# A change to a kernel

A Trainium2 kernel in raw Bass. Each change is traced through the code before it is run; then its result is given, and at the end why.

## The inputs

From the reference program:

~~~python
D_MODEL = 1024
BATCH = 1
SEQ = 256
DEPTH = 1
D_MIX = 512
N_BRANCH = 3
GLA_HEADS = 4
GLA_DK = 64
GLA_DV = 128
GLA_RANK = 16
GLA_TAU = 16.0
GLA_CHUNK = 64
POOL_WINDOWS = (2, 4, 8, 16)
POOL_GROUPS = 4
POOL_GC = D_MIX // POOL_GROUPS
MOBA_HEADS = 8
MOBA_DH = D_MIX // MOBA_HEADS
MOBA_BLOCK = 256
MOBA_TOPK = 3
MOBA_QBLOCK = 128
D_FF = -(-8 * D_MODEL // (3 * 256)) * 256
EPS = 1e-6
NEG = -1e30
IN_SIZES = (GLA_HEADS * GLA_DK, GLA_HEADS * GLA_DK, GLA_HEADS * GLA_DV, GLA_RANK,
            GLA_HEADS * GLA_DV, D_MIX, D_MIX, D_MIX, D_MIX, N_BRANCH * D_MODEL)
D_IN = sum(IN_SIZES)
CHUNK = 64
NEG_BIG = -1e30
HG_HEADS = 8
HG_DK = 128
HG_DV = 128
HG_QK = HG_HEADS * HG_DK
HG_W = HG_HEADS * HG_DV
ML_HEADS = 4
ML_DQK = 128
ML_DV = 256
ML_CONV = 4
ML_QK = ML_HEADS * ML_DQK
ML_W = ML_HEADS * ML_DV
MB_HEADS = 16
MB_P = 64
MB_GROUPS = 4
MB_N = 128
MB_CONV = 4
MB_W = MB_HEADS * MB_P
MB_CONV_DIM = MB_W + 2 * MB_GROUPS * MB_N
D_FF_2 = 2816
FFN_CONV = 3
def setup_inputs(seed=0):
    out = dict(first_inputs(seed))
    for name, value in second_inputs(seed + 1).items():
        if name != "x":
            out[name + "_2"] = value
    return out
def setup_inputs(seed=0):
    import zlib
    import numpy as np
    out = dict(_drawn_inputs(seed))
    spreads = {}
    factors = {'hg_norm_g_2': 7.161,
     'ml_conv_b_2': 8.0,
     'ml_norm_g_2': 7.109,
     'mb_conv_b_2': 6.664,
     'mb_d_2': 4.949,
     'mb_norm_g_2': 3.735,
     'ffn_conv_b_2': 6.475,
     'norm2_g_2': 5.228}
    for name, (base, spread) in spreads.items():
        noise = np.random.default_rng([zlib.crc32(name.encode()), seed]).standard_normal(out[name].shape)
        drawn = base * np.exp(spread * noise) if base else spread * noise
        out[name] = jnp.asarray(drawn.astype(out[name].dtype))
    for name, factor in factors.items():
        out[name] = (out[name] * factor).astype(out[name].dtype)
    return out
~~~

## The kernel

This version passes the check below. Parts that the changes do not touch are left out, as marked.

~~~python
import concourse.bass as bass
from concourse import mybir
from contextlib import ExitStack
import numpy as np
F32 = mybir.dt.float32
F32R = mybir.dt.float32r
I32 = mybir.dt.int32
ACT = mybir.ActivationFunctionType
ALU = mybir.AluOpType
AX = mybir.AxisListType
T = 256
D = 1024
KT = D // 128
FF = 2816
FT = FF // 128
PW = 2048
EPS = 1e-6
NEG = -1e30
RING = 3
LEVELS = [128, 64, 32, 16, 8, 4, 2, 1]
GQ, GK, GR, GV = 0, 2, 4, 8
MQ, MK, MV = 12, 16, 20
PU, GATE1 = 24, 28
HQ, HFG, HI, HG, HK = 0, 8, 16, 24, 48
LQ, LK, LV, LO = 32, 36, 40, 24
XS, XB, XC, XZ = 0, 8, 12, 16
GATE2 = [32, 40, 32]
SQ = 40
POST_GAIN = {1: 32, 3: 32, 6: 12}
MASKS = 52
ROWS_W = 48
OUT = 0
POOL_TILES = 53
# ... lines 34 to 46 left out
SSD_ORDER = [(what, _order[:n].count(what)) for n, what in enumerate(_order)]
LAST_O = _order.rindex("o")
# ... lines 49 to 68 left out
NPAIRS = FFN2 + NF
PAIR = dict(enumerate(PAIRS1)) | {BLK2 + n: s for n, s in enumerate(PAIRS2)}
W_GLA, W_MOBA, W_BRANCH, W_OUT = (6, 8), (14, 12), (26, 6), (32, 4)
W_START = (0, 6)
# ... lines 73 to 75 left out
def taken(p):
    who = {"copy": "act_taken", "tanh": "act_taken", "copyA": "act_taken", "none": None}.get(PAIR[p][1], "dve_taken")
    act = ("copy", "tanh", "copyA")
    return who, sum((PAIR[x][1] in act) == (who == "act_taken") for x in PAIR if x <= p and PAIR[x][1] != "none")
COLS = {}
# ... lines 81 to 87 left out
NCOLS = _n
CIDENT, CLEVEL = 0, 128
CPAST = CLEVEL + 8 * 128
CHEAD, CINV = CPAST + 384, CPAST + 415
CSEL = CINV + 64
NCONST = CSEL + 20
# ... lines 94 to 111 left out
def causal_mask():
    s, t = np.arange(128)[:, None], np.arange(128)[None, :]
    return np.where(s <= t, 0.0, NEG).astype(np.float32)
def build(nc, *arrays):
    with ExitStack() as ctx:
        program(nc, ctx, *arrays)
def program(nc, ctx, stream, xt, cols, consts, masks, g1w, g2w, poolw, rows_w, rows, gains, out):
    def sb(name, shape, dt=F32):
        return ctx.enter_context(nc.sbuf_tensor(name, shape, dt))
    sems = {}
    def S(name):
        if name not in sems:
            sems[name] = ctx.enter_context(nc.semaphore(name))
        return sems[name]
# ... lines 126 to 128 left out
    X = sb("X", [128, 2, D])
    HF = sb("HF", [128, KT, T])
    XH = sb("XH", [128, KT, T], F32R)
    XL = sb("XL", [128, KT, T], F32R)
    y_at = nc.sbuf_base
    Y = sb("Y", [128, 32, T], F32R)
    U = nc.alloc_sbuf_tensor_at("U", [128, 16, T], F32, offset=y_at + 16 * T * 4)
    P = sb("P", [128, POOL_TILES, T])
    C = sb("C", [128, NCONST])
    CR = sb("CR", [128, 276], F32R)
    PC = sb("PC", [128, NCOLS])
    G1W = sb("G1W", [128, KT * 16])
    RW = sb("RW", [68, 8])
    SC = sb("SC", [128, 128])
    R = sb("R", [36, 7 * T])
    RF = sb("RF", [128, 384], F32R)
    SM = R[0:16, 0:3 * T]
    LR = R[32:36, 0:6 * T].rearrange("p (a t) -> p a t", a=6)
    DR = R[0:16, 3 * T:7 * T].rearrange("p (a t) -> p a t", a=4)
    G2W, PLW = U[0:16, 4:5, :].rearrange("p a t -> p (a t)"), U[:, 6:8, :].rearrange("p a t -> p (a t)")
    pp = [ctx.enter_context(nc.psum_tensor(f"pp{i}", [128, 512], F32)) for i in range(RING)]
    pm = ctx.enter_context(nc.psum_tensor("pm", [128, 5 * 512], F32))
# ... lines 151 to 153 left out
    ident = C[:, CIDENT:CIDENT + 128]
    def col(name, i=0):
        return PC[:, COLS[name] + i:COLS[name] + i + 1]
    CHUNKS = [(0, 0), (0, 1), (1, 0), (1, 1)]
    def scaled(h, c):
        return P[:, OUT + 4 * h + 2 * c:OUT + 4 * h + 2 * c + 2, :].rearrange("p a t -> p (a t)")
    def chunk(h, c):
        return X[:, h, c * 512:c * 512 + 512]
    block = ctx.enter_context(nc.Block())
    @block.sync
    def _(sp):
        def load(p, slot):
            src = stream[p] if isinstance(p, int) else stream[bass.ds(p, 1), :, :].rearrange("a p n -> p (a n)")
            sp.dma_start(raw[:, slot, :], src).then_inc(arrived[slot], 16)
        for h in range(2):
            sp.dma_start(X[:, h, :], xt[:, h, :]).then_inc(S(f"x_loaded{h}"), 16)
        sp.dma_start(C[:, 0:CLEVEL], consts[:, 0:CLEVEL]).then_inc(S("consts_loaded"), 16)
        sp.dma_start(PC[:, :], cols).then_inc(S("cols_loaded"), 16)
        for p in range(RING):
            load(p, p)
        sp.dma_start(C[:, CLEVEL:], consts[:, CLEVEL:]).then_inc(S("tables_loaded"), 16)
        sp.dma_start(P[:, MASKS, 0:128], masks).then_inc(S("masks_loaded"), 16)
        for name, dst, src in (("G1W", G1W, g1w), ("G2W", G2W, g2w), ("PLW", PLW, poolw), ("RW", RW, rows)):
            sp.dma_start(dst[:, :], src).then_inc(S(f"loaded_{name}"), 16)
        whole = (NPAIRS - RING) // RING
        with sp.Fori(1, 1 + whole) as i:
            for slot in range(RING):
                sp.wait_ge(lo_ready, i * RING + (slot + 1 - RING))
                load(i * RING + slot, slot)
        for p in range(RING * (1 + whole), NPAIRS):
            sp.wait_ge(lo_ready, p - RING + 1)
            load(p, p % RING)
        for n, (h, c) in enumerate(CHUNKS):
            sp.wait_ge(S("result_ready"), n + 1)
            sp.dma_start(out[:, h, c * 512:c * 512 + 512], scaled(h, c)).then_inc(S("result_stored"), 16)
        sp.wait_ge(S("result_stored"), 64)
    def bank(n):
        return pm[:, n * 512:(n + 1) * 512]
    def split_hi(act, p, slot, turn):
        act.wait_ge(arrived[slot], turn * 16 + 16)
        if not isinstance(p, int) or p >= RING:
            act.wait_ge(pair_done, p - (RING - 1))
        act.activation(whi[:, slot, :], raw[:, slot, :], ACT.Copy).then_inc(hi_ready, 1)
    def split_lo(dve, p, slot):
        dve.wait_ge(hi_ready, p + 1)
        if not isinstance(p, int) or p >= RING:
            dve.wait_ge(pair_done, p - (RING - 1))
        dve.tensor_tensor(wlo[:, slot, :], raw[:, slot, :], whi[:, slot, :].bitcast(F32), ALU.subtract).then_inc(lo_ready, 1)
    def three_passes(pe, dst, lhs, rhs, first, last, **kw):
        for n, (a, b) in enumerate(((lhs[0], rhs[0]), (lhs[0], rhs[1]), (lhs[1], rhs[0]))):
            done = pe.matmul(dst, a, b, start=first and n == 0, stop=last and n == 2, **kw)
        return done
    def first_pair(pe, slot, rewrite):
        for need, passes in (("x_hi", ((whi, XH), (wlo, XH))), ("x_lo", ((whi, XL),))):
            for k in range(KT):
                if k % 2 == 0:
                    pe.wait_ge(S(need), 4 * rewrite + k // 2 + 1)
                for half in range(2):
                    at = k * 256 + half * 128
                    for w, x in passes:
                        done = pe.matmul(pp[slot][:, half * 256:half * 256 + 256], w[:, slot, at:at + 128], x[:, k, :],
                                         start=need == "x_hi" and k == 0 and half == 0 and w is whi,
                                         stop=need == "x_lo" and k == KT - 1, skip_group_check=True)
        done.then_inc(pair_done, 1)
# ... lines 218 to 251 left out
    def out_pair(pe, p, slot, n, rewrite):
# ... lines 253 to 258 left out
        order = [(kq, h) for kq in range(4) for h in range(2)] if kh == 0 else [(kq, h) for h in range(2) for kq in range(4)]
# ... lines 260 to 267 left out
        done.then_inc(pair_done, 1)
    def token_passes(pe, dst, slot, k, h, at, first, last):
        t = slice(h * 128, h * 128 + 128)
        pe.matmul(dst, XH[:, k, t], whi[:, slot, at:at + 512], start=first, stop=False, skip_group_check=True)
        pe.matmul(dst, XH[:, k, t], wlo[:, slot, at:at + 512], start=False, stop=False, skip_group_check=True)
        return pe.matmul(dst, XL[:, k, t], whi[:, slot, at:at + 512], start=False, stop=last, skip_group_check=True)
    def evac_act(act, p, spec):
# ... lines 275 to 278 left out
        if kind == "copy":
            act.activation(P[:, at:at + 2, :], ps[:, :].rearrange("p (a t) -> p a t", a=2), ACT.Copy,
                           scale=arg).then_inc(S("act_taken"), 1)
        elif kind == "tanh":
            act.activation(P[:, at:at + 2, :], ps[:, :].rearrange("p (a t) -> p a t", a=2), ACT.Tanh,
                           scale=arg).then_inc(S("act_taken"), 1)
        elif kind == "copyA":
            act.activation(P[:, at:at + arg + 1:arg, :], ps[:, :].rearrange("p (a t) -> p a t", a=2),
                           ACT.Copy).then_inc(S("act_taken"), 1)
        elif kind == "conv":
            for h in range(2):
                act.activation(P[:, at + h, :], ps[:, h * 256:h * 256 + 256], ACT.Identity,
                               bias=col("conv_b", arg + h), scale=col("conv_w", 72 + arg + h)).then_inc(conv_started, 1)
    dve_count = {"conv": 0}
    def evac_dve(dve, p, spec):
# ... lines 294 to 314 left out
        elif kind == "mix2":
# ... lines 316 to 318 left out
            dst = HF[:, 2 * at:2 * at + 2, :] if arg == 0 else P[:, g:g + 2, :]
            dve.scalar_tensor_tensor(dst, P[:, g:g + 2, :], 1.0, flat, ALU.add, ALU.mult).then_inc(S("dve_taken"), 1)
            if arg:
                dve.wait_ge(*own)
# ... lines 323 to 349 left out
    def wait_evac(eng, p, of=("act_taken", "dve_taken")):
        found = {}
        for x in PAIR:
            if x <= p and taken(x)[0]:
                who, n = taken(x)
                found[who] = n
        for who, n in found.items():
            if who in of:
                eng.wait_ge(S(who), n)
    chains = {}
    def mark(eng, ins):
        name = "chain_" + chains["names"][id(eng)]
        chains[name] = chains.get(name, 0) + 1
        ins.then_inc(S(name), 1)
        return chains[name]
    def settled(eng, n):
        eng.wait_ge(S("chain_" + chains["names"][id(eng)]), n)
    def link(eng, ins):
        settled(eng, mark(eng, ins))
    class Stream:
        def __init__(self, eng, who):
            self.eng, self.who, self.p = eng, who, 0
            chains.setdefault("names", {})[id(eng)] = who
        def start(self):
            for p in range(2):
                if self.who == "act":
                    split_hi(self.eng, p, p, 0)
                elif self.who == "dve":
                    split_lo(self.eng, p, p)
        def ahead(self, p):
            if p + 2 < NPAIRS:
                if self.who == "act":
                    split_hi(self.eng, p + 2, (p + 2) % RING, (p + 2) // RING)
                elif self.who == "dve":
                    split_lo(self.eng, p + 2, (p + 2) % RING)
        def evac(self, p):
            if p in PAIR:
                if self.who == "act":
                    evac_act(self.eng, p, PAIR[p])
                elif self.who == "dve":
                    evac_dve(self.eng, p, PAIR[p])
        def go(self, n=1):
            for _ in range(n):
                p = self.p
                if p >= self.stop:
                    return
                if self.who == "pe" and PAIR[p][0] == "T":
                    out_pair(self.eng, p, p % RING, PAIR[p][2], self.rewrite)
                elif self.who == "pe":
                    if p - RING in PAIR:
                        who, n = taken(p - RING)
                        self.eng.wait_ge(S(who), n)
                    pair_matmuls(self.eng, p, p % RING, PAIR[p][0], self.rewrite)
                    self.rewrite = None
                else:
                    self.ahead(p)
                    if p > self.first:
                        self.evac(p - 1)
                self.p += 1
        def window(self, first, n, rewrite=None):
            assert self.p == first, (self.p, first)
            self.first, self.stop, self.rewrite = first, first + n, rewrite
        def finish(self):
            self.go(self.stop - self.p)
            if self.who != "pe":
                self.evac(self.stop - 1)
    def acc(h, c):
        return bank(3 + h - 2 * c)
    ORDER_OUT = [(0, 0), (1, 0), (0, 1), (1, 1)]
    ORDER_DOWN = CHUNKS
    def wait_acc(eng, use, n):
        last = (FFN1, BLK2, FFN2, NPAIRS)[use]
        if use in (0, 2):
            if n % 2:
                eng.wait_ge(pair_done, last if n == 3 else last - 1)
            else:
                eng.wait_ge(S("acc_done"), (0, 2, 5, 7)[use] + n // 2 + 1)
        elif n == 3:
            eng.wait_ge(pair_done, last)
        else:
            eng.wait_ge(S("acc_done"), (0, 2, 5, 7)[use] + n + 1)
    def stat(n, i):
        at = 88 + 10 * (n % 3) + i
        return SC[:, at:at + 1]
    def norm_act(act, n, use=None, loaded=False, updated=None):
        order = CHUNKS if use is None else (ORDER_OUT if use in (0, 2) else ORDER_DOWN)
        for i, (h, c) in enumerate(order):
            if use is not None:
                wait_acc(act, use, i)
            elif loaded:
                act.wait_ge(S(f"x_loaded{h}"), 16)
            else:
                act.wait_ge(S("x_updated"), updated + i + 1)
            if i >= 2:
                act.wait_ge(S("norm_partial"), 4 * n + i - 1)
            act.activation(P[:, SQ + 2 * (i % 2):SQ + 2 + 2 * (i % 2), :].rearrange("p a t -> p (a t)"), acc(h, c) if use is not None else chunk(h, c),
                           ACT.Square, accum_out=stat(n, 2 * h + c)).then_inc(S("norm_partial"), 1)
            if i == 0 and use in (1, 3):
                load_sqrt(act)
            if c == 1:
                act.wait_ge(S("norm_partial"), 4 * n + i + 1)
                act.wait_ge(S("norm_bias"), 2 * n + h + 1)
                act.activation(stat(n, 6 + h), stat(n, 2 * h + 1), ACT.Sqrt, bias=stat(n, 4 + h), scale=1.0 / D)\
                   .then_inc(S("norm_rms"), 1)
    def norm_bias(dve, n, h, i):
        dve.wait_ge(S("norm_partial"), 4 * n + i + 1)
        dve.tensor_scalar(stat(n, 4 + h), stat(n, 2 * h), 1.0 / D, EPS, ALU.mult, ALU.add).then_inc(S("norm_bias"), 1)
    def norm_scale(dve, n, h):
        dve.wait_ge(S("norm_rms"), 2 * n + h + 1)
        link(dve, dve.reciprocal(stat(n, 8 + h), stat(n, 6 + h)))
    def post_dve(dve, n, use):
        gain = words(POST_GAIN[n], 0, D)
        dve.wait_ge(S("gain_loaded"), 16 * (n // 2 + 1))
        written = {}
        for i, (h, c) in enumerate(ORDER_OUT if use in (0, 2) else ORDER_DOWN):
            dve.wait_ge(S("norm_partial"), 4 * n + i + 1)
            written[h, c] = mark(dve, dve.tensor_tensor(scaled(h, c), acc(h, c), gain[:, c * 512:c * 512 + 512], ALU.mult))
            if c == 0:
                norm_bias(dve, n, h, i)
                continue
            norm_scale(dve, n, h)
            settled(dve, written[h, 1])
            for k in range(2):
                dve.scalar_tensor_tensor(chunk(h, k), scaled(h, k), stat(n, 8 + h), chunk(h, k), ALU.mult, ALU.add)\
                   .then_inc(S("x_updated"), 1)
    def add_dve(dve, use):
        for i, (h, c) in enumerate(CHUNKS):
            wait_acc(dve, use, (ORDER_OUT if use in (0, 2) else ORDER_DOWN).index((h, c)))
            dve.tensor_tensor(chunk(h, c), chunk(h, c), acc(h, c), ALU.add).then_inc(S("x_updated"), 1)
    def scale_dve(dve, n):
        for h in range(2):
            norm_bias(dve, n, h, 2 * h)
            norm_scale(dve, n, h)
            for c in range(2):
                dve.tensor_scalar(scaled(h, c), chunk(h, c), stat(n, 8 + h), None, ALU.mult).then_inc(S("x_scaled"), 1)
    def turn_lo(dve, n, gain):
        for k in range(0, KT, 2):
            dve.wait_ge(S("x_hi"), 4 * rewrites[n] + k // 2 + 1)
            for j in range(k, k + 2):
                i = dve.scalar_tensor_tensor(XL[:, j, :], turned(j), col(gain, j), XH[:, j, :].bitcast(F32), ALU.mult, ALU.subtract)
            i.then_inc(S("x_lo"), 1)
    def keep_dve(dve, gain):
        for j in range(KT):
            i = dve.tensor_scalar(HF[:, j, :], turned(j), col(gain, j), None, ALU.mult)
        i.then_inc(S("h_kept"), 1)
    def turned(j):
        return bank(1 + j // 2)[:, (j % 2) * 256:(j % 2) * 256 + 256]
    def turn_pe(pe, r):
        for h in range(2):
            for j in range(KT):
                if j % 4 == 0:
                    pe.wait_ge(S("x_scaled"), 4 * r + 2 * h + j // 4 + 1)
                i = pe.transpose(turned(j)[:, h * 128:h * 128 + 128], scaled(h, j // 4)[:, (j % 4) * 128:(j % 4) * 128 + 128], ident)
                if h == 1 and j % 2:
                    i.then_inc(S("x_turned"), 1)
    def turn_act(act, n, r, gain):
        for j in range(KT):
            if j % 2 == 0:
                act.wait_ge(S("x_turned"), 4 * r + j // 2 + 1)
            i = act.activation(XH[:, j, :], turned(j), ACT.Identity, scale=col(gain, j))
            if j % 2:
                i.then_inc(S("x_hi"), 1)
    def load_sqrt(act):
        link(act, act.activation(SC[:, 123:124], SC[:, 125:126], ACT.Sqrt))
    rewrites = {0: 0, 2: 2, 4: 3, 5: 5}
    mixes = {1: 1, 2: 4}
    def lo_part(dve, base, k, scale=1.0):
        dve.wait_ge(S("x_hi"), base + k // 2 + 1)
        dve.scalar_tensor_tensor(XL[:, k:k + 2, :], HF[:, k:k + 2, :], scale, XH[:, k:k + 2, :].bitcast(F32),
                                 ALU.mult, ALU.subtract).then_inc(S("x_lo"), 1)
    def mix_act(act, b, k):
        act.wait_ge(S(f"mixed_ready{b}"), k + 2 if b == 1 else k // 2 + 1)
        act.activation(XH[:, k:k + 2, :], HF[:, k:k + 2, :], ACT.Copy, scale=0.5).then_inc(S("x_hi"), 1)
    eps1, eps4, one, eps16 = (SC[:, 127:128], SC[:, 126:127], SC[:, 125:126], SC[:, 124:125])
    def words(tile, start, n):
        return P[:, :, :].rearrange("p a t -> p (a t)")[:, tile * T + start:tile * T + start + n]
    def head_of(m, h):
        return C[:, CHEAD + 15 - h:CHEAD + 15 - h + m]
    def row_sel(rows, h, n=128, at=0):
        return C[at:at + rows, CIDENT + at + h:CIDENT + at + h + 1].to_broadcast([rows, n])
    def gated(r):
        if r == 0:
            return dict(nt=2, hp=2, dk=64, q=P[:, GQ:GQ + 2, :], k=P[:, GK:GK + 2, :], b=HF[:, 0:2, :], d=HF[:, 2:4, :],
                        z=(HF[:, 4:6, :], HF[:, 6:8, :]), s=HF[:, 4:6, :], l=HF[:, 2:4, :], A=34, o=GQ, r=GR, v=lambda v, h: words(GV + 2 * v, h * 128, 128),
                        scale=1.0 / 16, y=0, gain="gla_norm")
        h0 = 4 * (r - 1)
        return dict(nt=4, hp=1, dk=128, q=P[:, HQ + h0:HQ + h0 + 4, :], k=P[:, HK:HK + 4, :] if r == 1 else U[:, 6:10, :], b=P[:, HFG + h0:HFG + h0 + 4, :],
                    d=HF[:, 0:4, :], z=(HF[:, 4:8, :], U[:, 10:14, :]), s=HF[:, 4:8, :] if r == 1 else P[:, LQ:LQ + 4, :],
                    l=HF[:, 0:4, :] if r == 1 else P[:, LK:LK + 4, :], A=None, o=HQ + h0, r=HG + h0,
                    v=lambda v, h: words(HI + 4 * v, (h0 + h) * 128, 128), scale=1.0, y=h0, gain="hg_norm")
    def blocks(ap, half):
        return ap.rearrange("p a t -> p (a t)").rearrange("p (n w) -> p n w", w=2 * half)
    def a_words(g, h):
        at = score_slot(g, h) * 384
        return gated_a(g)[:, at:at + 384]
    def score_slot(g, h):
        tile, j = divmod(h, g["hp"])
        return j * 2 + tile if g["hp"] == 2 else h
    def gated_a(g):
        return words(g["A"], 0, 1536) if g["A"] is not None else U[:, 0:6, :].rearrange("p a t -> p (a t)")
    def level_mask(n, dt):
        m = C[:, CLEVEL + n * 128:CLEVEL + (n + 1) * 128]
        return (m.bitcast(dt) if dt != F32 else m).unsqueeze(1).unsqueeze(1).to_broadcast([128, 4, 2, 128])
    LEVEL_SLOTS = ((1, 2, 3, 4, 5, 7), (1, 2, 3, 4, 5, 6, 7), (1, 2, 3, 4, 5, 6))
    VALUES = (W_GLA[0] - 1, BLK2 + 9, BLK2 + 13)
    COPIED, MASKED = (1, 2, 3), (0, 4, 5, 6, 7, 8)
    def taken_scores(eng, r, n):
        if n in COPIED:
            eng.wait_ge(S("scores_copied"), 3 * r + COPIED.index(n) + 1)
        else:
            eng.wait_ge(S("scores_masked"), 6 * r + MASKED.index(n) + 1)
    def gated_pe(pe, r, st):
        g = gated(r)
# ... lines 563 to 620 left out
    def gated_logits_act(act):
        act.wait_ge(S("logit_ready"), 1)
        for t in range(2):
            act.activation(HF[:, 2 + t, :], bank(3)[:, t * 256:t * 256 + 256], ACT.Identity, bias=col("gla_b_g", t))\
               .then_inc(S("gate_logits"), 1)
    def gated_tanh_act(act, r):
        g = gated(r)
        act.activation(g["s"], g["q"], ACT.Tanh, scale=0.5).then_inc(S("hg_tanh"), 1)
        act.activation(g["k"], g["b"], ACT.Tanh, scale=0.5).then_inc(S("hg_tanh"), 1)
    def gated_log_act(act, r):
        z = gated(r)["s"]
        act.wait_ge(S("gate_abs"), r + 1)
        link(act, act.activation(z, z, ACT.Exp))
        act.activation(z, z, ACT.Ln, bias=one).then_inc(S("gate_log"), 1)
    def gated_act(act, r, st):
        def exponentials(n, r=r):
            g = gated(r)
            act.wait_ge(S("gated_diff_ready"), 8 * r + n + 1)
            if n >= 2:
                act.wait_ge(S("scores_ready"), 9 * r + n)
            half = LEVELS[n]
            d, z = blocks(g["d"], half), blocks(g["z"][n % 2], half)
            act.activation(z[:, :, half:], d[:, :, half:], ACT.Exp, scale=g["scale"]).then_inc(S("gated_exp"), 1)
            act.activation(z[:, :, :half], d[:, :, :half], ACT.Exp, scale=-g["scale"]).then_inc(S("gated_exp"), 1)
        g = gated(r)
        A = gated_a(g).rearrange("p (h j t) -> p h j t", h=4, j=3)
        def copy_scores(n):
            act.wait_ge(S("scores_ready"), 9 * r + n + 1)
            taken_scores(act, r, 0)
            ps = pm[:, 1024 * (n % 2):1024 * (n % 2) + 1024].rearrange("p (h u t) -> p h u t", h=4, u=2)
            if n == 1:
                i = act.activation(A[:, :, 1, :], ps[:, :, 0, :], ACT.Copy)
            elif n == 2:
                i = act.activation(A[0:64, :, 0::2, 64:128], ps[0:64, :, :, 64:128], ACT.Copy)
            else:
                for at in (0, 64):
                    i = act.activation(A[at:at + 32, :, 0::2, at + 32:at + 64], ps[at:at + 32, :, :, at + 32:at + 64], ACT.Copy)
            i.then_inc(S("scores_copied"), 1)
# ... lines 659 to 669 left out
        act.wait_ge(S("gated_exp"), 2 * (8 * r + 8))
        act.activation(GD(g), P[:, g["r"]:g["r"] + 4, :], ACT.Tanh, scale=0.5).then_inc(S("gated_r_tanh"), 1)
        act.wait_ge(S("gated_o_ready"), r + 1)
        act.activation(P[:, g["o"]:g["o"] + 4, :], pm[:, 0:1024].rearrange("p (a t) -> p a t", a=4), ACT.Copy)\
# ... lines 674 to 678 left out
        act.wait_ge(S("gated_sums"), r + 1)
        act.activation(SM[0:4, 0:256], bank(2)[0:4, 0:256], ACT.Sqrt, bias=eps4[0:4], scale=4.0 / 128).then_inc(S("gated_rms"), 1)
        st.go(1)
        if r == 1:
            exponentials(0, 2)
        act.wait_ge(S("gated_y_ready"), r + 1)
        act.activation(Y[:, g["y"]:g["y"] + 4, :], P[:, g["o"]:g["o"] + 4, :], ACT.Copy).then_inc(S("gated_y_hi"), 1)
    def GD(g):
        return HF[:, 0:4, :]
    def gated_logits(g, r):
        return HF[:, 2:4, :] if r == 0 else g["b"]
    def gated_gates_dve(dve, r):
        g = gated(r)
        z, logits = g["s"], gated_logits(g, r)
        if r == 0:
            dve.wait_ge(S("gate_logits"), 2)
        else:
            dve.wait_ge(S("hg_tanh"), 2 * r - 1)
            link(dve, dve.scalar_tensor_tensor(g["q"], z, 1.0, g["q"], ALU.add, ALU.mult))
            dve.wait_ge(S("hg_tanh"), 2 * r)
            link(dve, dve.tensor_scalar(g["k"], g["k"], -0.25, 0.25, ALU.mult, ALU.add))
        dve.scalar_tensor_tensor(z, logits, -1.0, logits, ALU.mult, ALU.min).then_inc(S("gate_abs"), 1)
# ... lines 701 to 713 left out
    def gated_dve(dve, r, st):
        g = gated(r)
        A = gated_a(g).rearrange("p (h j t) -> p h j t", h=4, j=3)
        def take(n):
            dve.wait_ge(S("scores_ready"), 9 * r + n + 1)
            ps = pm[:, 1024 * (n % 2):1024 * (n % 2) + 1024].rearrange("p (h u t) -> p h u t", h=4, u=2)
            if n == 0:
                i = dve.tensor_tensor(A[:, :, 0::2, :], ps, level_mask(7, F32), ALU.mult)
            else:
                if n == 4:
                    taken_scores(dve, r, 3)
                i = dve.copy_predicated(A[:, :, 0::2, :], level_mask(n - 2, I32), ps)
            i.then_inc(S("scores_masked"), 1)
            taken_scores(dve, r, n)
        def y_low(r):
            g = gated(r)
            o = P[:, g["o"]:g["o"] + 4, :]
            dve.wait_ge(S("gated_y_hi"), r + 1)
            dve.tensor_tensor(Y[:, 8 + g["y"]:12 + g["y"], :], o, Y[:, g["y"]:g["y"] + 4, :].bitcast(F32), ALU.subtract)\
               .then_inc(S("gated_y_done"), 1)
        def differences(n, g=g):
            half = LEVELS[n]
            b, d = blocks(g["b"], half), blocks(g["d"], half)
            dve.tensor_tensor(d, b, b[:, :, half - 1:half].to_broadcast(list(b.shape)), ALU.subtract).then_inc(S("gated_diff_ready"), 1)
# ... lines 738 to 762 left out
        link(dve, dve.scalar_tensor_tensor(o, o, col(g["gain"]), GD(g), ALU.mult, ALU.mult))
# ... lines 764 to 766 left out
        dve.wait_ge(S("gated_rms"), r + 1)
        dve.reciprocal(SM[0:4, 256:512], SM[0:4, 0:256]).then_inc(S("gated_rsqrt"), 1)
        st.go(1)
        dve.wait_ge(S("gated_norm_spread"), r + 1)
# ... lines 771 to 773 left out
    def head_rows(h):
        return slice(64 * (h % 2), 64 * (h % 2) + 64), h // 2
    def probs(h):
        return HF[:, :, :].rearrange("p a t -> p (a t)")[:, (h % 2) * 384:(h % 2) * 384 + 384]
    def turned_probs(h):
        return words(4, (h % 2) * 384, 384)
# ... lines 780 to 813 left out
    def moba_act(act, st):
        st.go(1)
        for n in range(10):
# ... lines 817 to 824 left out
            if 1 <= n < 9:
                h = n - 1
                act.wait_ge(S("moba_turned"), h + 1)
                if h >= 2:
                    act.wait_ge(S("moba_o"), h // 2)
                act.activation(turned_probs(h), bank(2)[:, 0:384], ACT.Copy).then_inc(S("moba_turned_copied"), 1)
        act.wait_ge(S("moba_o"), 4)
        for b in range(2):
# ... lines 833 to 939 left out
    SPREADS = (((slice(32, 36), slice(96, 100)), LR[:, 3, :]), ((slice(0, 16), slice(64, 80)), DR[:, 1, :]))
    SPREAD_COLUMNS = ((slice(0, 256), slice(0, 256)), (slice(256, 384), slice(128, 256)))
    def spread_row(pe, dst, n, last):
        sel = CR[:, 256 + n:257 + n].to_broadcast([128, 128])
        return pe.matmul(dst[:, 0:384], sel, RF[:, :], start=True, stop=last, skip_group_check=True)
    EW = 16
# ... lines 946 to 1063 left out
    TMP, CB, MW = 24, 48, 8
    def cb_words(g):
        return words(CB, g * 384, 384) if g < 3 else words(MW, 1536, 384)
    def decayed(h):
        return words(MW, (h % 4) * 384, 384)
# ... lines 1069 to 1152 left out
    def ssd_dve(dve, st):
        for n, at in enumerate((XB, XS, XZ)):
            for b in range(2):
                dve.wait_ge(S("mb_tanh"), 2 * n + b + 1)
                x = P[:, at + 4 * b:at + 4 * b + 4, :]
                dve.scalar_tensor_tensor(x, P[:, TMP + 4 * b:TMP + 4 * b + 4, :], 1.0, x, ALU.add, ALU.mult).then_inc(S("mb_silu"), 1)
        for g in range(4):
            dve.wait_ge(S("mb_cb"), g + 1)
# ... lines 1161 to 1163 left out
        for h in range(17):
# ... lines 1165 to 1174 left out
            if h and h % 2 == 0:
                t = h // 2 - 1
                dve.wait_ge(S("mb_o"), h // 2)
                x = P[:, XS + t, :]
                dve.scalar_tensor_tensor(x, x, col("mb_d", t), bank(2 + t % 2)[:, 0:256], ALU.mult, ALU.add).then_inc(S("mb_y"), 1)
        dve.wait_ge(S("mb_y"), 8)
        for b in range(2):
            x = P[:, XS + 4 * b:XS + 4 * b + 4, :]
            dve.tensor_tensor(x, x, P[:, XZ + 4 * b:XZ + 4 * b + 4, :], ALU.mult).then_inc(S("mb_u"), 1)
        dve.wait_ge(S("mb_rms"), 1)
        dve.reciprocal(SM[0:4, 256:512], SM[0:4, 0:256]).then_inc(S("mb_rsqrt"), 1)
        st.go(1)
        dve.wait_ge(S("mb_spread"), 1)
# ... lines 1188 to 1214 left out
    def down_pe(pe, b, p, slot, j, parity):
        pe.wait_ge(lo_ready, p + 1)
        first = isinstance(j, int) and j == 0
# ... lines 1218 to 1232 left out
        done.then_inc(pair_done, 1)
    def hidden_passes(pe, dst, slot, y, h, at, first, last):
        t = slice(h * 128, h * 128 + 128)
        pe.matmul(dst, Y[:, y, t], whi[:, slot, at:at + 512], start=first, stop=False, skip_group_check=True)
        pe.matmul(dst, Y[:, y, t], wlo[:, slot, at:at + 512], start=False, stop=False, skip_group_check=True)
        return pe.matmul(dst, Y[:, 4 + y, t], whi[:, slot, at:at + 512], start=False, stop=last, skip_group_check=True)
# ... lines 1239 to 1257 left out
    def temps(par):
        return [P[:, 16 + 4 * par + n, :] for n in range(4)]
    def fcol(name, k):
        return PC[:, COLS[name] + k:COLS[name] + k + 1] if isinstance(k, int) else PC[:, bass.ds(k + COLS[name], 1)]
    def act_turn(act, b, p, slot, turn, prev, late):
        if prev is not None:
# ... lines 1264 to 1268 left out
            if b == 0:
                act.activation(th, gate, ACT.Tanh, scale=0.5).then_inc(S("up_tanh"), 1)
            else:
                act.activation(cg, gate, ACT.Identity, bias=fcol("ffn_conv_b", g), scale=fcol("ffn_conv_w", g + 88)).then_inc(S("up_conv"), 1)
                act.activation(cu, value, ACT.Identity, bias=fcol("ffn_conv_b", g + 22), scale=fcol("ffn_conv_w", g + 110)).then_inc(S("up_conv"), 1)
        if turn is not None:
            split_hi(act, p + 2, slot, turn)
        if prev is not None:
            if b:
                act.wait_ge(S("up_taps"), 3 * g + 3)
                act.activation(th, cg, ACT.Tanh, scale=0.5).then_inc(S("up_tanh"), 1)
            act.wait_ge(S("up_product"), n)
            act.activation(Y[:, par, :], pr, ACT.Copy).then_inc(S("hidden_hi"), 1)
    def dve_turn(dve, b, p, slot, turn, prev, late):
        if prev is not None:
# ... lines 1284 to 1287 left out
            if b:
                dve.wait_ge(S("up_conv"), 2 * g + 2)
                for k in (1, 0):
                    lag = 2 - k
                    for c, src, off in ((cg, gate, 0), (cu, value, 22)):
                        if k == 0:
                            dve.wait_ge(S("up_taps"), 3 * g + (2 if off else 1))
                        i = dve.scalar_tensor_tensor(c[:, lag:], src[:, 0:256 - lag], fcol("ffn_conv_w", g + (44 * k + off)),
                                                     c[:, lag:], ALU.mult, ALU.add)
                        i.then_inc(S("up_taken" if k == 0 and off else "up_taps"), 1)
        if late is not None:
            g2, par2 = late
# ... lines 1300 to 1304 left out
        if prev is not None:
            dve.wait_ge(S("up_tanh"), n)
            if b:
                dve.wait_ge(S("up_taken"), g + 1)
            dve.scalar_tensor_tensor(pr, th, 1.0, cg if b else gate, ALU.add, ALU.mult).then_inc(S("up_gated"), 1)
            dve.wait_ge(S("up_gated"), n)
            dve.scalar_tensor_tensor(pr, pr, 0.5, cu if b else value, ALU.mult, ALU.mult).then_inc(S("up_product"), 1)
    def ffn_side(eng, b, turn_fn):
        f = F0[b]
        def turn(n, g=None, late=None):
            at = f + n + 2
            turn_fn(eng, b, f + n, at % RING, at // RING if at < NPAIRS and n < 32 else None,
                    None if g is None else (g, (f + n - 1) % RING, g % 4), None if late is None else (late, late % 4))
        turn(0)
        turn(1, 0)
        turn(2, 1, 0)
        turn(3, 2, 1)
        turn(4, 3, 2)
        with eng.Fori(0, 4) as i:
            for j, (g, late) in enumerate(((None, 3), (4, None), (5, 4), (None, 5), (6, None), (7, 6))):
                n = 5 + j
                at = f + n + 2
                turn_fn(eng, b, i * 6 + (f + n), at % RING, i * 2 + at // RING,
                        None if g is None else (i * 4 + g, (f + n - 1) % RING, g % 4),
                        None if late is None else (i * 4 + late, late % 4))
        turn(29, None, 19)
        turn(30, 20)
        turn(31, 21, 20)
        turn(32, None, 21)
# ... lines 1334 to 1398 left out
    def _(act):
# ... lines 1400 to 1402 left out
        norm_act(act, 0, loaded=True)
# ... lines 1404 to 1409 left out
        act.wait_ge(S("g1_ready"), 1)
        act.activation(SM[0:16, 0:256], bank(4)[0:16, 0:256], ACT.Copy).then_inc(S("g1_copied"), 1)
        st.finish()
        st.window(*W_GLA)
        wait_evac(act, W_GLA[0] - 1)
        act.wait_ge(S("tables_loaded"), 16)
        act.wait_ge(S("masks_loaded"), 16)
        act.activation(CR[:, 0:128], C[:, CIDENT:CIDENT + 128], ACT.Copy).then_inc(S("masks_rounded"), 1)
        act.activation(CR[:, 128:256], P[:, MASKS, 0:128], ACT.Copy).then_inc(S("masks_rounded"), 1)
        act.activation(CR[:, 256:276], C[:, CSEL:CSEL + 20], ACT.Copy).then_inc(S("masks_rounded"), 1)
        gated_logits_act(act)
        gated_log_act(act, 0)
# ... lines 1422 to 1435 left out
        load_sqrt(act)
        act.dma_start(words(ROWS_W, 0, KT * 68), rows_w).then_inc(S("rows_w_loaded"), 16)
        act.dma_start(words(POST_GAIN[1], 0, D), gains[0]).then_inc(S("gain_loaded"), 16)
        st.window(*W_OUT)
        st.go(3)
        norm_act(act, 1, use=0)
        norm_act(act, 2, updated=0)
        turn_act(act, 2, 1, "norm_ffn_pre")
        st.finish()
        act.dma_start(words(POST_GAIN[3], 0, D), gains[1]).then_inc(S("gain_loaded"), 16)
        ffn_side(act, 0, act_turn)
        norm_act(act, 3, use=1)
        norm_act(act, 4, updated=4)
# ... lines 1449 to 1467 left out
        st.window(*W_SSD)
        wait_evac(act, W_SSD[0] - 1)
        ssd_act(act, st)
        st.finish()
        st.window(*W_BRANCH2)
        st.go(3)
        mix_act(act, 2, 0)
        st.go(1)
        mix_act(act, 2, 2)
        st.finish()
        mix_act(act, 2, 4)
        mix_act(act, 2, 6)
        load_sqrt(act)
        st.window(*W_OUT2)
        st.go(3)
        norm_act(act, 5, updated=8)
        turn_act(act, 5, 3, "norm2_g")
        st.finish()
        act.dma_start(words(POST_GAIN[6], 0, D), gains[2]).then_inc(S("gain_loaded"), 16)
        ffn_side(act, 1, act_turn)
        norm_act(act, 6, updated=12)
    @block.vector
    def _(dve):
        st = Stream(dve, "dve")
        for n, v in ((127, EPS), (126, 4 * EPS), (125, 1.0), (124, 16 * EPS)):
            dve.memset(SC[:, n:n + 1], v).then_inc(S("scalars_set"), 1)
        zeros = HF[:, 0:2, :].rearrange("p a t -> p (a t)")[:, 0:384]
        link(dve, dve.memset(zeros, 0.0))
        dve.tensor_copy(RF[:, :], zeros).then_inc(S("scalars_set"), 1)
        dve.wait_ge(S("consts_loaded"), 16)
        dve.wait_ge(S("cols_loaded"), 16)
        for h in range(2):
            dve.wait_ge(S(f"x_loaded{h}"), 16)
        scale_dve(dve, 0)
        split_lo(dve, 0, 0)
        turn_lo(dve, 0, "norm_mix_pre")
        split_lo(dve, 1, 1)
# ... lines 1505 to 1557 left out
        st.finish()
        st.window(*W_SSD)
        wait_evac(dve, W_SSD[0] - 1)
        ssd_dve(dve, st)
        st.finish()
        st.window(*W_BRANCH2)
        st.go(3)
        lo_part(dve, 4 * mixes[2], 0, 0.5)
        st.go(1)
        lo_part(dve, 4 * mixes[2], 2, 0.5)
        st.finish()
        lo_part(dve, 4 * mixes[2], 4, 0.5)
        lo_part(dve, 4 * mixes[2], 6, 0.5)
        st.window(*W_OUT2)
        st.go(3)
        add_dve(dve, 2)
        scale_dve(dve, 5)
        turn_lo(dve, 5, "norm2_g")
        st.finish()
        ffn_side(dve, 1, dve_turn)
        add_dve(dve, 3)
        dve.wait_ge(S("gain_loaded"), 48)
        gain = words(POST_GAIN[6], 0, D)
        for h in range(2):
            norm_bias(dve, 6, h, 2 * h)
            norm_scale(dve, 6, h)
            for c in range(2):
                dve.scalar_tensor_tensor(scaled(h, c), chunk(h, c), stat(6, 8 + h), gain[:, c * 512:c * 512 + 512], ALU.mult, ALU.mult)\
                   .then_inc(S("result_ready"), 1)
def pair_columns(w, cols):
    return w[:, cols].reshape(KT, 128, 256).transpose(1, 0, 2).reshape(128, PW)
def weight_stream(i):
    s = np.empty((NPAIRS, 128, PW), np.float32)
    n = 0
    def put(a):
        nonlocal n
        s[n] = a
        n += 1
    def span(w, start, width):
        for c in range(start, start + width, 256):
            put(pair_columns(w, slice(c, c + 256)))
    def tokens(w):
        for kh in range(2):
            for c in range(2):
                put(w[kh * 512:kh * 512 + 512, c * 512:c * 512 + 512].reshape(4, 128, 512).transpose(1, 0, 2).reshape(128, PW))
    w = i["w_in"][0]
    q, k, v, g1, r, u, mq, mk, mv, gates = np.cumsum([0, 256, 256, 512, 16, 512, 512, 512, 512, 512]).tolist()
    for start, width in ((q, 256), (k, 256), (r, 512), (v, 512), (mq, 512), (mk, 512), (mv, 512), (u, 512), (gates, 3072)):
        span(w, start, width)
    branches = [i[f"w_branch_{x}"][0] for x in "abc"]
    for j in range(6):
        groups = [divmod(4 * j + g, 3) for g in range(4)]
        put(np.concatenate([branches[br][:, m * 128:m * 128 + 128].reshape(4, 128, 128).transpose(1, 0, 2).reshape(128, 512)
                            for m, br in groups], 1))
    tokens(i["w_out"][0])
    def ffn(gate, up, down):
        def one(g):
            put(np.concatenate([gate[:, g * 128:g * 128 + 128].reshape(KT, 128, 128),
                                up[:, g * 128:g * 128 + 128].reshape(KT, 128, 128)], 2).transpose(1, 0, 2).reshape(128, PW))
        def two(j):
            put(down[j * 256:j * 256 + 256].reshape(2, 128, 1024).transpose(1, 0, 2).reshape(128, PW))
        one(0)
        one(1)
        for j in range(1, FT // 2):
            one(2 * j)
            one(2 * j + 1)
            two(j - 1)
        two(FT // 2 - 1)
    ffn(i["ffn_w_gate"][0], i["ffn_w_up"][0], i["ffn_w_down"][0])
    w = i["w_in_2"][0]
    hq, hf, hi, hg, lqk, lv, lif, lo, z, xbc, dt, gates = np.cumsum(
        [0, 1024, 1024, 1024, 1024, 1024, 1024, 8, 1024, 1024, 2048, 16]).tolist()
    for start, width in (*((at + 512 * half, 512) for half in range(2) for at in (hf, hq)),
                         *((at + 512 * half, 512) for half in range(2) for at in (hi, hg)), (lqk, 1024), (lv, 1024),
                         *(((xbc if what == "x" else lo) + 256 * j, 256) for what, j in SSD_ORDER), (z, 1024)):
        span(w, start, width)
    for b, name in enumerate(("w_br_hg_2", "w_br_ml_2", "w_br_mb_2")):
        span(w, gates + 1024 * b, 1024)
        span(i[name][0], 0, 1024)
    tokens(i["w_out_2"][0])
    up = i["w_up_2"][0]
    ffn(up[:, :FF], up[:, FF:], i["w_down_2"][0])
    assert n == NPAIRS, n
    return s
def channel_columns(i):
    def cols(v):
        return np.asarray(v).reshape(-1, 128).T
    parts = [cols(i[k][0]) for k in ("norm_mix_pre", "norm_ffn_pre", "gla_b_g", "gla_norm",
                                     "pool_scale", "norm1_g_2", "hg_norm_g_2", "ml_norm_g_2")]
    parts += [cols(np.repeat(i["mb_d_2"][0], 64)), cols(i["mb_norm_g_2"][0]), cols(i["norm2_g_2"][0])]
    parts += [cols(np.concatenate([i["ml_conv_b_2"][0], i["mb_conv_b_2"][0]]))]
    parts += [cols(np.concatenate([i["ml_conv_w_2"][0][k], i["mb_conv_w_2"][0][k]])) for k in range(4)]
    parts += [cols(i["ffn_conv_b_2"][0])] + [cols(i["ffn_conv_w_2"][0][k]) for k in range(3)]
    return np.ascontiguousarray(np.concatenate(parts, 1))
def kernel(**inputs):
# ... lines 1653 to 1655 left out
    def small(w):
        return np.ascontiguousarray(w.reshape(KT, 128, -1).transpose(1, 0, 2).reshape(128, -1))
# ... lines 1658 to 1677 left out
    aps = [nc.dram_tensor(k, a.shape, F32, kind="ExternalInput").ap() for k, a in arrays.items()]
    out = nc.dram_tensor("out", (128, 2, D), F32, kind="ExternalOutput").ap()
# ... lines 1680 to 1683 left out
~~~

## The check

Each version is built for the chip and then run in the instruction-level simulator with its race detector on. The run must end, and the outputs must be finite and agree with the reference within bounds. A version can fail by a data race, a semaphore race, a deadlock, NaN or inf, wrong values, a read of memory that it has not written, or a refusal by the build. The simulator fills memory that was never written with NaN and refuses most reads of bytes that still belong to an earlier tile. The race detector takes semaphore waits and drains, with what follows from them, as order. Queue order serves between TensorE's matmuls and transposes, except in the row-tile case below; on another engine it does not order a compute instruction's write after an earlier compute instruction's read, whatever the distance. It also counts as data races, when nothing orders them, two engines on one PSUM bank and 32-partition quadrant, reads included; two matmuls from different row tiles of one tiling mode into one bank and quadrant; and two Pool instructions in which different Q7 cores both read or both write the same 16 partitions, the cores being counted from each operand's start partition. A wait on an engine's compute instruction covers its earlier compute instructions. Most reads of SBUF or PSUM bytes last written under another tensor's name are refused, padding included.

## Change 1, to the kernel above

~~~diff
--- before.py
+++ after.py
@@ -183,8 +183,8 @@
         for p in range(RING * (1 + whole), NPAIRS):
             sp.wait_ge(lo_ready, p - RING + 1)
             load(p, p % RING)
-        for n, (h, c) in enumerate(CHUNKS):
-            sp.wait_ge(S("result_ready"), n + 1)
+        for h, c in CHUNKS:
+            sp.wait_ge(S(f"result_ready{h}{c}"), 1)
             sp.dma_start(out[:, h, c * 512:c * 512 + 512], scaled(h, c)).then_inc(S("result_stored"), 16)
         sp.wait_ge(S("result_stored"), 64)
     def bank(n):
@@ -431,8 +431,10 @@
     def stat(n, i):
         at = 88 + 10 * (n % 3) + i
         return SC[:, at:at + 1]
-    def norm_act(act, n, use=None, loaded=False, updated=None):
-        order = CHUNKS if use is None else (ORDER_OUT if use in (0, 2) else ORDER_DOWN)
+    def norm_act(act, n, use=None, loaded=False, updated=None, order=None):
+        order = order or (CHUNKS if use is None else (ORDER_OUT if use in (0, 2) else ORDER_DOWN))
+        if n in (3, 6):
+            load_sqrt(act)
         for i, (h, c) in enumerate(order):
             if use is not None:
                 wait_acc(act, use, i)
@@ -444,8 +446,6 @@
                 act.wait_ge(S("norm_partial"), 4 * n + i - 1)
             act.activation(P[:, SQ + 2 * (i % 2):SQ + 2 + 2 * (i % 2), :].rearrange("p a t -> p (a t)"), acc(h, c) if use is not None else chunk(h, c),
                            ACT.Square, accum_out=stat(n, 2 * h + c)).then_inc(S("norm_partial"), 1)
-            if i == 0 and use in (1, 3):
-                load_sqrt(act)
             if c == 1:
                 act.wait_ge(S("norm_partial"), 4 * n + i + 1)
                 act.wait_ge(S("norm_bias"), 2 * n + h + 1)
@@ -457,31 +457,55 @@
     def norm_scale(dve, n, h):
         dve.wait_ge(S("norm_rms"), 2 * n + h + 1)
         link(dve, dve.reciprocal(stat(n, 8 + h), stat(n, 6 + h)))
+    def post_gain(dve, n, use, h, c):
+        dve.wait_ge(S("norm_partial"), 4 * n + (ORDER_OUT if use in (0, 2) else ORDER_DOWN).index((h, c)) + 1)
+        gain = words(POST_GAIN[n], 0, D)[:, c * 512:c * 512 + 512]
+        return mark(dve, dve.tensor_tensor(scaled(h, c), acc(h, c), gain, ALU.mult))
+    def post_add(dve, n, h, gained):
+        for c in range(2):
+            settled(dve, gained[c])
+            dve.scalar_tensor_tensor(chunk(h, c), scaled(h, c), stat(n, 8 + h), chunk(h, c), ALU.mult, ALU.add)\
+               .then_inc(S("x_updated"), 1)
     def post_dve(dve, n, use):
-        gain = words(POST_GAIN[n], 0, D)
         dve.wait_ge(S("gain_loaded"), 16 * (n // 2 + 1))
-        written = {}
-        for i, (h, c) in enumerate(ORDER_OUT if use in (0, 2) else ORDER_DOWN):
-            dve.wait_ge(S("norm_partial"), 4 * n + i + 1)
-            written[h, c] = mark(dve, dve.tensor_tensor(scaled(h, c), acc(h, c), gain[:, c * 512:c * 512 + 512], ALU.mult))
-            if c == 0:
-                norm_bias(dve, n, h, i)
-                continue
-            norm_scale(dve, n, h)
-            settled(dve, written[h, 1])
-            for k in range(2):
-                dve.scalar_tensor_tensor(chunk(h, k), scaled(h, k), stat(n, 8 + h), chunk(h, k), ALU.mult, ALU.add)\
-                   .then_inc(S("x_updated"), 1)
-    def add_dve(dve, use):
-        for i, (h, c) in enumerate(CHUNKS):
-            wait_acc(dve, use, (ORDER_OUT if use in (0, 2) else ORDER_DOWN).index((h, c)))
-            dve.tensor_tensor(chunk(h, c), chunk(h, c), acc(h, c), ALU.add).then_inc(S("x_updated"), 1)
+        if use == 0:
+            first = [post_gain(dve, n, use, 0, 0)]
+            norm_bias(dve, n, 0, 0)
+            second = [post_gain(dve, n, use, 1, 0)]
+            norm_bias(dve, n, 1, 1)
+            first.append(post_gain(dve, n, use, 0, 1))
+            norm_scale(dve, n, 0)
+            post_add(dve, n, 0, first)
+            second.append(post_gain(dve, n, use, 1, 1))
+        else:
+            first = [post_gain(dve, n, use, 0, 0)]
+            norm_bias(dve, n, 0, 0)
+            first.append(post_gain(dve, n, use, 0, 1))
+            norm_scale(dve, n, 0)
+            post_add(dve, n, 0, first)
+            norm_bias(dve, n, 1, 2)
+            second = [post_gain(dve, n, use, 1, 0), post_gain(dve, n, use, 1, 1)]
+        norm_scale(dve, n, 1)
+        post_add(dve, n, 1, second)
+    def add_dve(dve, use, h, c):
+        wait_acc(dve, use, (ORDER_OUT if use in (0, 2) else ORDER_DOWN).index((h, c)))
+        dve.tensor_tensor(chunk(h, c), chunk(h, c), acc(h, c), ALU.add).then_inc(S("x_updated"), 1)
+    def diagonal_scale(dve, n, h):
+        norm_scale(dve, n, h)
+        dve.tensor_scalar(scale_of(h), ident, stat(n, 8 + h), None, ALU.mult).then_inc(S("x_scaled"), 1)
     def scale_dve(dve, n):
         for h in range(2):
             norm_bias(dve, n, h, 2 * h)
-            norm_scale(dve, n, h)
-            for c in range(2):
-                dve.tensor_scalar(scaled(h, c), chunk(h, c), stat(n, 8 + h), None, ALU.mult).then_inc(S("x_scaled"), 1)
+            diagonal_scale(dve, n, h)
+    def last_gain(dve, h, c):
+        link(dve, dve.tensor_tensor(scaled(h, c), chunk(h, c), words(POST_GAIN[6], c * 512, 512), ALU.mult))
+    def last_scale_dve(dve, h, c):
+        dve.tensor_scalar(scaled(h, c), scaled(h, c), stat(6, 8 + h), None, ALU.mult).then_inc(S(f"result_ready{h}{c}"), 1)
+    def last_scale_act(act, h, c):
+        act.wait_ge(S("last_scales"), h + 1)
+        act.activation(scaled(h, c), scaled(h, c), ACT.Copy, scale=stat(6, 8 + h)).then_inc(S(f"result_ready{h}{c}"), 1)
+    def scale_of(h):
+        return P[:, 44, h * 128:h * 128 + 128]
     def turn_lo(dve, n, gain):
         for k in range(0, KT, 2):
             dve.wait_ge(S("x_hi"), 4 * rewrites[n] + k // 2 + 1)
@@ -496,10 +520,9 @@
         return bank(1 + j // 2)[:, (j % 2) * 256:(j % 2) * 256 + 256]
     def turn_pe(pe, r):
         for h in range(2):
+            pe.wait_ge(S("x_scaled"), 2 * r + h + 1)
             for j in range(KT):
-                if j % 4 == 0:
-                    pe.wait_ge(S("x_scaled"), 4 * r + 2 * h + j // 4 + 1)
-                i = pe.transpose(turned(j)[:, h * 128:h * 128 + 128], scaled(h, j // 4)[:, (j % 4) * 128:(j % 4) * 128 + 128], ident)
+                i = pe.matmul(turned(j)[:, h * 128:h * 128 + 128], X[:, h, j * 128:j * 128 + 128], scale_of(h), start=True, stop=True)
                 if h == 1 and j % 2:
                     i.then_inc(S("x_turned"), 1)
     def turn_act(act, n, r, gain):
@@ -1480,12 +1503,14 @@
         load_sqrt(act)
         st.window(*W_OUT2)
         st.go(3)
-        norm_act(act, 5, updated=8)
+        norm_act(act, 5, updated=8, order=ORDER_OUT)
         turn_act(act, 5, 3, "norm2_g")
         st.finish()
         act.dma_start(words(POST_GAIN[6], 0, D), gains[2]).then_inc(S("gain_loaded"), 16)
         ffn_side(act, 1, act_turn)
         norm_act(act, 6, updated=12)
+        last_scale_act(act, 0, 1)
+        last_scale_act(act, 1, 1)
     @block.vector
     def _(dve):
         st = Stream(dve, "dve")
@@ -1570,20 +1595,36 @@
         lo_part(dve, 4 * mixes[2], 6, 0.5)
         st.window(*W_OUT2)
         st.go(3)
-        add_dve(dve, 2)
-        scale_dve(dve, 5)
+        add_dve(dve, 2, 0, 0)
+        add_dve(dve, 2, 1, 0)
+        norm_bias(dve, 5, 0, 0)
+        norm_bias(dve, 5, 1, 1)
+        add_dve(dve, 2, 0, 1)
+        add_dve(dve, 2, 1, 1)
+        diagonal_scale(dve, 5, 0)
+        diagonal_scale(dve, 5, 1)
         turn_lo(dve, 5, "norm2_g")
         st.finish()
         ffn_side(dve, 1, dve_turn)
-        add_dve(dve, 3)
         dve.wait_ge(S("gain_loaded"), 48)
-        gain = words(POST_GAIN[6], 0, D)
-        for h in range(2):
-            norm_bias(dve, 6, h, 2 * h)
-            norm_scale(dve, 6, h)
-            for c in range(2):
-                dve.scalar_tensor_tensor(scaled(h, c), chunk(h, c), stat(6, 8 + h), gain[:, c * 512:c * 512 + 512], ALU.mult, ALU.mult)\
-                   .then_inc(S("result_ready"), 1)
+        add_dve(dve, 3, 0, 0)
+        last_gain(dve, 0, 0)
+        add_dve(dve, 3, 0, 1)
+        norm_bias(dve, 6, 0, 0)
+        last_gain(dve, 0, 1)
+        add_dve(dve, 3, 1, 0)
+        dve.wait_ge(S("norm_rms"), 13)
+        dve.reciprocal(stat(6, 8), stat(6, 6)).then_inc(S("last_scales"), 1)
+        dve.wait_ge(S("last_scales"), 1)
+        last_scale_dve(dve, 0, 0)
+        add_dve(dve, 3, 1, 1)
+        norm_bias(dve, 6, 1, 2)
+        last_gain(dve, 1, 0)
+        last_gain(dve, 1, 1)
+        dve.wait_ge(S("norm_rms"), 14)
+        dve.reciprocal(stat(6, 9), stat(6, 7)).then_inc(S("last_scales"), 1)
+        dve.wait_ge(S("last_scales"), 2)
+        last_scale_dve(dve, 1, 0)
 def pair_columns(w, cols):
     return w[:, cols].reshape(KT, 128, 256).transpose(1, 0, 2).reshape(128, PW)
 def weight_stream(i):
~~~

### Trace

1. The diff, hunk by hunk.
 - Store loop: one `result_ready{h}{c}` semaphore per chunk, wait value 1, source `scaled(h, c)` (P tiles 0-7).
 - `norm_act`: gains an `order` argument; `load_sqrt` now stands at the front for n = 3 and 6 (SC column 123).
 - `post_dve`: split into `post_gain` and `post_add`, with separate sequences for use 0 and the others; semaphores `norm_partial`, `x_updated`, chain.
 - `add_dve`: one chunk per call.
 - `diagonal_scale`: writes `scale_of(h)`, P tile 44, columns 0-127 or 128-255; `x_scaled` now 2 per norm.
 - `last_gain`, `last_scale_dve`, `last_scale_act`: final scaling on P tiles 0-7, semaphore `last_scales`.
 - `turn_pe`: matmul of X by the diagonal into banks 1-4, in place of the transpose.
 - ACT tail: norm 5 in ORDER_OUT; two final scalings on ACT.
 - DVE tail: norm 5 adds in ORDER_OUT; the final norm interleaved with `add_dve(dve, 3, ...)`.

2. Does the new matmul compute the same transpose? `pe.matmul(turned(j)..., X[:, h, j*128:...], scale_of(h), start=True, stop=True)` gives out[m, n] = sum over k of X[k, m]·diag[k, n] = X[n, m]·s[n]. That is the scaled transpose. Both operands are fp32 in SBUF at partition 0, K = 128, N = 128, output 512 bytes inside one bank. Each matmul is a closed group that accumulates onto nothing, so a bit clear over the bank costs nothing. Legal and correct.

3. Are `x_scaled` counts consistent? Norms 0, 2, 4 and 5 give r = 0..3 and two increments each. `pe.wait_ge(S("x_scaled"), 2 * r + h + 1)`: r=0 waits 1, 2; r=1 waits 3, 4; r=3 waits 7, 8, the final total. They agree. The exact `turn_pe` call sites are left out, but ACT's printed calls use r = 0-based numbers such as `turn_act(act, 5, 3, ...)`.

4. Is tile 44 free at each norm? The square scratch is tiles 40-43, post gains are 32-35 or 12-15, FFN temps start at 16 and end at 23, and `scaled` is 0-7. At norm 0 `ident` is ready through `consts_loaded`, and the tile is written before PE reads it. GATE1 spans 28-51, so norm 2 overwrites a gate tile: its readers precede `mixed_ready`, then ACT's `x_hi`, PE's accumulation, and ACT's `norm_rms`, on which DVE waits before the diagonal write. At norm 5 the last gate set is at 32-39. For half 1, PE may still read columns 0-127 while DVE writes 128-255: disjoint bytes. The evacuation code is partly left out, yet later pairs follow the turn matmuls on PE. No conflict appears.

5. PE now reads X directly. X comes from DMA at norm 0; DVE waits on `x_loaded0` and `x_loaded1` before `x_scaled`, so PE inherits that order. At norms 2, 4 and 5 the X updates are earlier DVE instructions than the `x_scaled` one, which covers them. Later X writes sit behind `x_turned`, `x_hi` and `pair_done`. Ordered.

6. Norms 1 and 3. For use 0, the order is gain 00, bias 0, gain 10, bias 1, gain 01, scale 0, add, gain 11, scale 1, add, as before. `settled(dve, gained[c])` covers each `scaled` read. For use 1, `norm_bias(dve, n, 1, 2)` waits `norm_partial` 4·3+3 = 15, which ACT gives without needing anything later on DVE. `x_updated` still rises (0,0), (0,1), (1,0), (1,1), matching `updated=0` and `updated=4` for CHUNKS.

7. Norm 5 in ORDER_OUT. ACT waits `x_updated` 9, 10, 11, 12 for (0,0), (1,0), (0,1), (1,1); DVE adds in that order. Bias 0 waits partial 21 and bias 1 waits partial 22; ACT reaches them after `x_updated` 9 and 10, both issued already. ACT's (0,1) needs `norm_bias` 11, available. Banks: add (1,0) reads bank 4 after `pair_done` last-1, when PE is on banks 1 and 2; add (0,1) reads bank 1 after `acc_done` 7. No cycle and no bank clash. Diagonals come after all four adds, so PE cannot overwrite banks 1-4 early.

8. `load_sqrt` at the front: it writes SC column 123, marked and settled on the ACT chain; the previous writer of that column was settled too. For n = 6 this only adds one such instruction. Sound.

9. Final DVE tail, first trip. Semaphore `gain_loaded` reaches 48. Then `add_dve(dve, 3, 0, 0)` waits `acc_done` 8 and issues `dve.tensor_tensor(chunk(h, c), chunk(h, c), acc(h, c), ALU.add).then_inc(S("x_updated"), 1)`, writing X[:, 0, 0:512] and raising `x_updated` to 13. The next DVE instruction is from `last_gain(dve, 0, 0)`: `dve.tensor_tensor(scaled(h, c), chunk(h, c), words(...), ALU.mult)`, reading X[:, 0, 0:512]. What orders this read after that write? `link` expands to `settled(eng, mark(eng, ins))`: its wait comes after the gain, not before it. DVE never waits on `x_updated`. The only waits nearby, `gain_loaded` and `acc_done`, precede the add. Nothing orders the pair.

10. Does queue order suffice on VectorE? The Trainium skill's Vector engine page states that the DRAIN between operations does not make a same-engine read-after-write safe; it measured stale tail columns without a semaphore. The check takes waits and drains as order and grants queue order to TensorE only. In the removed tail, `norm_bias` waited on `norm_partial`, raised by an ACT square that itself waited on `x_updated`; that round trip ordered the read of X. The new tail removed it for this pair.

11. Second trip: add (0,1) raises `x_updated` to 14; `norm_bias(dve, 6, 0, 0)` waits `norm_partial` 25, the square of (0,0), which needs only 13. `last_gain(dve, 0, 1)` then reads X[:, 0, 512:1024] without an ordering wait either. Third: `last_gain(1, 0)` follows partial 27, which depends on `x_updated` 15, so it is covered. Fourth: `last_gain(1, 1)` follows the link of gain (1,0), a later DVE instruction than add (1,1); covered.

12. The remaining tail. The reciprocal raises `last_scales` after gains (0,0) and (0,1), so ACT's `last_scale_act(act, 0, 1)` reads settled data; DVE waits 1 and 2 for its own scalings. ACT waits 2 for (1,1). `norm_rms` 13 and 14 match 2·6+h+1. Each of four `result_ready` semaphores gets one increment, and ACT and DVE touch different chunks. No deadlock.

13. Weighing: the diagonal transpose, the counts and the reordered norms hold. The fault is the unordered read-after-write on X[:, 0, 0:512] in the final norm, repeated for (0,1). It is present on every schedule, since the instructions are adjacent in one queue. Values may even come out right, but the race detector should report the pair. The forecast is a data race.

Verdict before the run: it fails with a data race (chance of passing: 6 in 100).

### Result

The version failed with a data race.

~~~text
RaceCondition: Single-core race (core 0)
READ(X) without proper synchronization with prior op WRITE(X) which is DVE instruction #961, but this READ is only synchronized with DVE instructions through #960.
Prior Instruction I-10731 : DVE TensorTensor wait:S[acc_done]>=8 out=[dt.float32@X_set:[[2048, 128], [1, 512]]] in=[dt.float32@X_set:[[2048, 128], [1, 512]], dt.float32@pm_set+1536:[[2560, 128], [1, 512]]] op=AluOpType.add  update:S[x_updated]++1
Current Instruction I-10732 : DVE TensorTensor out=[dt.float32@P_set:[[13568, 128], [1, 512]]] in=[dt.float32@X_set:[[2048, 128], [1, 512]], dt.float32@P_set+3072:[[13568, 128], [1, 512]]] op=AluOpType.mult  update:S[chain_dve]++1
~~~

## Trying a fix

Step 9 found it: READ(X) in I-10732 is `last_gain(dve, 0, 0)`, and WRITE(X) in I-10731, DVE #961, is `add_dve(dve, 3, 0, 0)`. Step 11 names the same slip for chunk (0, 1). `last_gain` needs a wait on `x_updated`, which serves every call.

~~~diff
--- before.py
+++ after.py
@@ -499,4 +499,5 @@
             diagonal_scale(dve, n, h)
     def last_gain(dve, h, c):
+        dve.wait_ge(S("x_updated"), 13 + 2 * h + c)
         link(dve, dve.tensor_tensor(scaled(h, c), chunk(h, c), words(POST_GAIN[6], c * 512, 512), ALU.mult))
     def last_scale_dve(dve, h, c):
~~~

Twelve increments of `x_updated` precede the last norm, and its adds raise 13 to 16 in the order (0,0), (0,1), (1,0), (1,1). Each gain then waits for its own chunk, already issued on VectorE, so no deadlock arises. The wait for 15 comes after add (1,1), whose increment follows the wait on `last_scales`, itself after add (1,0). The remaining risk is a hidden race in the final scalings or stores; it looks small. Chance of passing: 90 in 100.

The patched version passed the check.

The run confirms that waits on `x_updated` end the report and that the interleaved tail passes the simulator's check; the patched version was not run on a chip. The patch cures the fault. By the trace's step 11 the last two gains were already covered, so their waits, for 15 and 16, add no order. No part of the change is given up. No run tested the wait for (0, 1) alone, so its need rests on the code.

## Why change 1 failed

The rule comes from the check: on VectorE only a wait or a drain, or what follows from them, orders a read after an earlier write.

In the kernel before the change, `norm_bias` and `norm_scale` stood between the adds and this read. Their `norm_partial` and `norm_rms` waits follow ACT squares that had waited for both adds of half 0. The `link` on the reciprocal in `norm_scale` also stood before the read, and it covers every earlier VectorE instruction, all four adds included.

For a chip, the Trainium skill's Vector engine page says the DRAIN does not make a same-engine read-after-write safe. Its stale cases are a `[P,1]` scalar and the tail of a just-written tile. Here the gain reads all 512 columns that the add just wrote, and no run here was on a chip, so harm is possible but unsettled.

The trace in hindsight. The forecast was right. Step 9 decided it, by asking what orders the read in the first `last_gain` after the add in front of it. Step 10 gives the supporting rule and the round trip through ACT that the change removed. Step 11 names a second unordered read, `last_gain(dve, 0, 1)`, behind `norm_partial` 25 only. The patched version waits for `x_updated` 14 there; no run shows that read reported. Recounted, 8, 13, 15, 25 and 27 hold. Steps 3 and 4 rested partly on left-out lines (the `turn_pe` calls and the evacuations of tile 44). The patched version leaves those parts as changed and passes, which settles both for the simulator.

To carry over. When a VectorE tail is interleaved so that an operation reads what an earlier one wrote, look for a wait before the read that covers the write; a `link` on the reader waits too late. Check which removed or moved `norm_bias` or `norm_scale` had supplied that wait, through another engine or by a `link` of its own.
